# A change to a kernel

A Trainium2 kernel in raw Bass. Each change is traced through the code before it is run; then its result is given, and at the end why.

## The inputs

From the reference program:

~~~python
D_MODEL = 1024
BATCH = 1
SEQ = 128
DEPTH = 2
DEC_BATCH = 1
DEC_SEQ = 512
PAST_LEN = 256
GRID_W = 64
HEAD_DIM = 64
N_Q_HEADS = 8
N_KV_HEADS = 2
GQA_GROUP = N_Q_HEADS // N_KV_HEADS
ATTN_WIDTH = N_Q_HEADS * HEAD_DIM
KV_WIDTH = N_KV_HEADS * HEAD_DIM
CONV_WIDTH = D_MODEL // 2
CONV_K = 3
POOL_WIDTH = D_MODEL // 2
POOL_WINDOWS = (2, 4, 8, 16)
POOL_GROUP = POOL_WIDTH // len(POOL_WINDOWS)
MIX_WIDTH = CONV_WIDTH + ATTN_WIDTH
EVEN_IN = 3 * CONV_WIDTH + ATTN_WIDTH + 2 * KV_WIDTH
ODD_IN = ATTN_WIDTH + 2 * KV_WIDTH + POOL_WIDTH
EVEN_SPLITS = (CONV_WIDTH, 2 * CONV_WIDTH, 3 * CONV_WIDTH, 3 * CONV_WIDTH + ATTN_WIDTH, 3 * CONV_WIDTH + ATTN_WIDTH + KV_WIDTH)
ODD_SPLITS = (ATTN_WIDTH, ATTN_WIDTH + KV_WIDTH, ATTN_WIDTH + 2 * KV_WIDTH)
Q_BLOCK = 128
WINDOW = 128
D_FF = 2816
N_EXPERTS = 8
TOP_K = 2
D_FF_EXPERT = 1024
ROPE_THETA = 10000.0
EPS = 1e-6
N_EVEN = (DEPTH + 1) // 2
N_ODD = DEPTH // 2
kernel_name = 'hybrid_flow_prefix_trunk'
~~~

The reference program's inputs, by name, type and shape:

~~~text
x_prompt: float32 [1, 128, 1024]
x_sample: float32 [1, 512, 1024]
cache_k: float32 [1, 2, 2, 256, 64]
cache_v: float32 [1, 2, 2, 256, 64]
c: float32 [1, 1024]
c_ctx: float32 [1024]
norm1: float32 [2, 1024]
norm2: float32 [2, 1024]
w_mod: float32 [2, 1024, 6144]
b_mod: float32 [2, 6144]
ev_w_in: float32 [1, 1024, 2304]
ev_conv: float32 [1, 3, 512]
ev_q_norm: float32 [1, 64]
ev_k_norm: float32 [1, 64]
ev_w_out: float32 [1, 1024, 1024]
od_w_in: float32 [1, 1024, 1280]
od_q_norm: float32 [1, 64]
od_k_norm: float32 [1, 64]
od_sink: float32 [1, 8]
od_pool_w: float32 [1, 4, 128, 128]
od_pool_scale: float32 [1, 512]
od_w_out: float32 [1, 1024, 1024]
ffn_w1: float32 [1, 1024, 2816]
ffn_w3: float32 [1, 1024, 2816]
ffn_w2: float32 [1, 2816, 1024]
moe_router: float32 [1, 1024, 8]
moe_router_b: float32 [1, 8]
moe_w1: float32 [1, 8, 1024, 1024]
moe_w3: float32 [1, 8, 1024, 1024]
moe_w2: float32 [1, 8, 1024, 1024]
~~~

## The kernel

This version passes the check below. Parts that the changes do not touch are left out, as marked.

~~~python
from contextlib import ExitStack
import concourse.bass as bass
from concourse import mybir
F32 = mybir.dt.float32
F32R = mybir.dt.float32r
I32 = mybir.dt.int32
U32 = mybir.dt.uint32
ALU = mybir.AluOpType
ACT = mybir.ActivationFunctionType
AX = mybir.AxisListType.X
P = 128
D = 1024
KT = D // P
LAT, CTX = 512, 128
TOK = LAT + CTX
TT = TOK // P
HALF = TOK // 2
PAST = 256
HD = 64
SCALE = HD ** -0.5
EPS = 1e-6
NMOD = 6 * D // P
SLAB = 256
NE = 8
MOD_FIRST = 16
SHIFT_PARTS = ((0, 2), (2, 2), (4, 2), (6, 1), (7, 1))
CAP = 192
SLOT_TILES = ((0, P), (P, CAP - P))
SMALL = P
MORE = -(-(TOK - CAP) // SMALL)
ROUNDS = 1 + MORE
NMORE = MORE * NE
MAX_MORE = (2 * TOK - 2 * (CAP - SMALL)) // SMALL
MAX_ITEMS = NE + MAX_MORE
COLS = 2 * MAX_ITEMS
STEPS_OF_RANK = [CAP + SMALL * r for r in range(MORE)] + [P, -1]
NSTEPS = len(STEPS_OF_RANK)
NEXT_COL = P * COLS - 1
FFN_PARTS = (8, 8, 6)
PADW = 8 + LAT + 16 + CTX + 8
CTX0 = 8 + LAT + 16
NEG = -1e30
# ... lines 43 to 49 stand in the diff
S_FFN = 13
S_MOE = 56
T_IN = (0, 134)
T_ATT = (18, 144)
T_OUT = (58, 184)
T_FFN = 66
T_TOK = 192
T_X = T_TOK + TT
T_MOE = T_X + TT
ITEM_TILES = 16 + 2
ITEM_SLABS = 12
T_W13 = T_MOE + 2
M_NORM = (0, 2, 3, 9)
M_V = (1, 8)
M_POOL = 4
M_LOGIT, M_TURN, M_RANK = 10, 11, 12
S_QKV = (6, 2)
O_ROT = (0, 15)
O_ATT = (5, 20)
P_CONV, P_FFN, P_MOE = 0, 4, 26
_KEPT = [("bmod", 2 * NMOD), ("norm1", 2 * KT), ("norm2", 2 * KT), ("conv", 12),
         ("pscale", 4), ("gain", 4), ("sink", 8), ("rbias", NE), ("edge", 64), ("ident", P), ("ones", P)]
_MIXER = [("kc", 2 * PAST), ("vc", 2 * PAST), ("poolw", 4 * P), ("rot", P), ("heads", 2), ("mprev", P),
          ("mnext", P), ("cos", LAT), ("sin", LAT)]
_ROUTE = [("router", KT * NE), ("upper", P), ("desc", NE), ("thr", NMORE), ("cand", NMORE),
          ("lower", NMORE * NMORE), ("jidx", MAX_MORE * NMORE), ("tok", 2 * TT), ("steps", NSTEPS), ("base", NE * NSTEPS),
          ("first", NE), ("ctx", TT), ("large", NE), ("lower8", NE * NE), ("jidx8", NE * NE)]
def offsets(table):
    out, at = {}, 0
    for name, n in table:
        out[name] = (at, n)
        at += n
    return out, at
KEPT, NKEPT = offsets(_KEPT)
# ... lines 84 to 90 stand in the diff
    out = []
    for b in range(4):
        out.append([(0, PAST, None)])
        for o, mask in ((-1, 0), (0, None), (1, 1)):
            if 0 <= b + o < 4:
# ... lines 96 to 102 stand in the diff
        b = t - PAST // P
        if layer == 0 or b < 0:
            out.append((t, 0, 4, {}))
        else:
            masks = {b + o: m for o, m in ((-1, 0), (1, 1)) if 0 <= b + o < 4}
            out.append((t, max(b - 1, 0), min(b + 2, 4), masks))
    return out
def build(nc, xT_d, kept_d, mixer_d, route_d, iota_d, slots0_d, cond_d, condT_d, wsh_d, wmod_d, ws_d, y_d, newk_d, newv_d, rows_d, slots_d, gates_d):
    with ExitStack() as ctx:
        def sb(name, shape, dt=F32, scope=ctx):
            return scope.enter_context(nc.sbuf_tensor(name, shape, dt))
        def sem(name):
            return ctx.enter_context(nc.semaphore(name))
        xT = sb("xT", [P, KT, TOK])
        raw = [sb(f"raw{i}", [P, 8, SLAB]) for i in range(2)]
        w_hi = [sb(f"w_hi{i}", [P, 8, SLAB], F32R) for i in range(2)]
        w_lo = [sb(f"w_lo{i}", [P, 8, SLAB], F32R) for i in range(2)]
        modraw = [sb(f"modraw{i}", [P, D]) for i in range(2)]
        kept = sb("kept", [P, NKEPT])
        modv = sb("modv", [P, 2 * NMOD, 2])
        gainA = sb("gainA", [P, KT, 2])
        scond = sb("scond", [P, 2, D])
        tmpA = sb("tmpA", [P, 2 * PADW])
        tmpB = sb("tmpB", [P, 2 * PADW])
        def kp(name, a=0, n=None):
            at, full = KEPT[name]
            return kept[:, at + a:at + (full if n is None else a + n)]
        def tA(c, n=TOK):
            return tmpA[:, c * PADW:c * PADW + n]
        def tB(c, n=TOK):
            return tmpB[:, c * PADW:c * PADW + n]
        with ExitStack() as r:
            mod_first = [sb("mod_first0", [P, 8, D], F32, r)]
            with ExitStack() as r2:
                mod_first.append(sb("mod_first1", [P, 8, D], F32, r2))
        with ExitStack() as r:
            h_hi = sb("h_hi", [P, KT, TOK], F32R, r)
            h_lo = sb("h_lo", [P, KT, TOK], F32R, r)
        with ExitStack() as r:
            h32 = sb("h32", [P, KT, TOK], F32, r)
            x_rows = sb("x_rows", [P, TT, D], F32, r)
        with ExitStack() as r:
            sb("h_again", [P, 2 * KT * TOK], F32, r)
            with ExitStack() as r2:
                mix_hi = sb("mix_hi", [P, KT, TOK], F32R, r2)
                mix_lo = sb("mix_lo", [P, KT, TOK], F32R, r2)
                q = sb("q", [P, 4, TOK], F32, r2)
                k = sb("k", [P, TOK], F32, r2)
                v = sb("v", [P, TOK], F32, r2)
            with ExitStack() as r2:
                z_sq = sb("z_sq", [P, 2, TOK], F32, r2)
                dump_in = sb("dump_in", [P, D], F32, r2)
                sb("gap0", [P, KT * TOK - 2 * TOK - D], F32, r2)
                z_rot = sb("z_rot", [P, 2, LAT], F32, r2)
                rstd_wide = sb("rstd_wide", [P, TOK], F32, r2)
                sb("gap1", [P, KT * TOK - 2 * LAT - TOK], F32, r2)
# ... lines 159 to 205 left out
        rows, gate_rows, y = six[:, 0:2], six[:, 2:4], six[:, 4:6]
# ... lines 207 to 248 left out
        zsq_ready, sums_done, root_ready, rstd_ready, spread_done, rotated, k_hi_done = (sem(n) for n in (
            "zsq_ready", "sums_done", "root_ready", "rstd_ready", "spread_done", "rotated", "k_hi_done"))
        pooled, pool_hi, pads_zero = sem("pooled"), sem("pool_hi"), sem("pads_zero")
        pool_step, cached_ready, keys_ready, q_hi_done, q_lo_done, max_ready, max_turned, max_in, sink_in = (sem(n) for n in (
            "pool_step", "cached_ready", "keys_ready", "q_hi_done", "q_lo_done", "max_ready", "max_turned", "max_in", "sink_in"))
# ... lines 254 to 265 left out
        copied, silu_done, gated = sem("copied"), sem("silu_done"), sem("gated")
        block = ctx.enter_context(nc.Block())
        def two(a):
            return a.rearrange("p (h n) -> p h n", h=2)
        def banks(pair):
            return pair[:].rearrange("p (h n) -> p h n", h=2)[:, :, 0:HALF]
        pieces = ((0, HALF, 0), (HALF, LAT, 0), (LAT, TOK, 1))
        def at_bank(a, b):
            return slice(a, b) if b <= HALF else slice(512 + a - HALF, 512 + b - HALF)
        def tiles_after(s):
            for s0, t0 in ((S_OUT[1], T_OUT[1]), (S_IN[1], T_IN[1]), (S_FFN, T_FFN), (S_OUT[0], T_OUT[0]), (0, 0)):
                if s >= s0:
                    return t0 + 2 * (s - s0) + 2
        def half(n, it=0, step=0):
            return n // 2 + it * (step // 2)
        def taken(eng, t, it=0, step=0):
            eng.wait_ge(tile_free[t % 2], half(t, it, step) + 1)
        def items(eng):
            eng.wait_ge(routed, 1)
            return eng.value_load(item_no[0:1, MAX_ITEMS:MAX_ITEMS + 1], min_val=NE - 1, max_val=MAX_ITEMS - 1)
        def each_item(eng, last_item, item):
            with eng.Fori(0, last_item) as j:
                item(j, False)
            item(last_item, True)
        def items_by_size(eng, large, small):
            last_item = items(eng)
            n_large = eng.value_load(item_no[0:1, MAX_ITEMS + 1:MAX_ITEMS + 2], min_val=1, max_val=NE)
            with eng.Fori(0, n_large) as j:
                large(j)
            with eng.Fori(n_large, last_item) as j:
                small(j, False)
            small(last_item, True)
            return last_item
        def slabs_done(j, c):
            return j * ITEM_SLABS + (S_MOE + c + 1)
        def gathered_view(part, x):
            return g_hl[:, 4 * x:4 * x + 4, part].rearrange("p (h k) n -> p h k n", h=2)
        def gather_banks(pair):
            return two(pair[:])[:, :, 0:2 * CAP].rearrange("p h (k n) -> p h k n", k=2)
        def hidden_parts(c, m):
            pair, at = pp[m], 512 * (c % 2)
            return pair[:, at:at + CAP], pair[:, at + CAP:at + 2 * CAP]
        def out_bank(m, sl, n):
            return (popr, pm)[n % 2][0:m, 512 * sl:512 * sl + SLAB]
        def turned_bank(i):
            return popr[:, 512 * (i % 2):512 * (i % 2) + SLAB]
        def norm_row(n):
            return (q[:, 0], q[:, 1], k[:], q[:, 2], q[:, 3])[n]
        def norm_tile(l, n):
            return T_IN[l] + 2 * S_QKV[l] + (0, 1, 2, 4, 5)[n]
        def unit_rows(u):
            g = u % 2
# ... lines 318 to 346 stand in the diff
            sp.dma_start(condT[:], condT_d).then_inc(condT_in, 16)
            def load_scale(b):
                sp.dma_start(mod_first[0][:, 2 * b:2 * b + 2], wmod_d[KT + 2 * b:KT + 2 * b + 2].rearrange("t p k -> p t k")
                             ).then_inc(mod_first_in[b], 16)
            def load_shift(b):
                at, n = SHIFT_PARTS[b]
                sp.dma_start(mod_first[1][:, at:at + n], wsh_d[:, at:at + n]).then_inc(sh_in[b], 16)
            def load_x(b):
                sp.dma_start(xT[:, 4 * b:4 * b + 4], xT_d[:, 4 * b:4 * b + 4]).then_inc(x_halves[b], 16)
            load_shift(0)
            sp.dma_start(scond[:], cond_d).then_inc(cond_in, 16)
            load_scale(0)
            load_shift(1)
            load_scale(1)
            load_x(0)
            load_scale(2)
            load_shift(2)
            load_x(1)
            load_scale(3)
            sp.dma_start(raw[0][:], ws_d[0].rearrange("p (k n) -> p k n", k=8)).then_inc(slab_in[0], 16)
            load_shift(3)
            load_shift(4)
            sp.dma_start(raw[1][:], ws_d[1].rearrange("p (k n) -> p k n", k=8)).then_inc(slab_in[1], 16)
            sp.dma_start(mixer[:], mixer_d).then_inc(mixer_in, 16)
            with sp.Fori(1, S_MOE // 2) as i:
                for c in range(2):
                    sp.wait_ge(w_lo_done, i * 2 + (c - 1))
                    sp.dma_start(raw[c][:], ws_d[bass.ds(i * 2 + c, 1)].rearrange("a p (k n) -> (a p) k n", k=8)
                                 ).then_inc(slab_in[c], 16)
            for c in range(2):
                sp.wait_ge(w_lo_done, S_MOE - 1 + c)
                sp.dma_start(raw[c][:], ws_d[S_MOE + c].rearrange("p (k n) -> p k n", k=8)).then_inc(slab_in[c], 16)
            sp.wait_ge(mod_kept, 5)
            sp.dma_start(raw[3][:], ws_d[S_MOE + 3].rearrange("p (k n) -> p k n", k=8)).then_inc(slab_in[3], 16)
            for t in range(TT):
                taken(sp, T_TOK + t)
                sp.dma_start(rows_d[t * P:(t + 1) * P], tok[:, t]).then_inc(rows_out, 16)
            sp.wait_ge(tile_done, T_X)
            sp.dma_start(raw[2][:], ws_d[S_MOE + 2].rearrange("p (k n) -> p k n", k=8)).then_inc(slab_in[2], 16)
            for t in range(TT):
                taken(sp, T_X + t)
                sp.dma_start(y_d[t * P:(t + 1) * P], x_rows[:, t]).then_inc(x_out, 16)
            for sl in range(2):
                sp.dma_start(y_d[TOK + sl * P:TOK + (sl + 1) * P], x_rows[:, sl]).then_inc(x_out, 16)
            sp.wait_ge(meta_out, 16 * 2 * TT)
            sp.dma_start(slots[:], slots_d.rearrange("(p c) n -> p c n", c=COLS)).then_inc(slots_in, 16)
            last_item = items(sp)
            def load(j, c, e):
                sp.wait_ge(w_lo_done, slabs_done(j, c - 4))
                c %= ITEM_SLABS
                sp.dma_start(raw[c % 4][:], ws_d[bass.ds(e * ITEM_SLABS + (S_MOE + c), 1)].rearrange("a p (k n) -> (a p) k n", k=8)
                             ).then_inc(slab_in[c % 4], 16)
            def item(j, last):
                e = sp.value_load(item_no[0:1, bass.ds(j, 1)], min_val=0, max_val=NE - 1)
                for c in range(4, ITEM_SLABS):
                    load(j, c, e)
                if not last:
                    e = sp.value_load(item_no[0:1, bass.ds(j + 1, 1)], min_val=0, max_val=NE - 1)
# ... lines 405 to 410 left out
        def _(pool):
# ... lines 412 to 429 left out
            def load_mods(a, b):
                with pool.Fori(a, b) as i:
                    for c in range(2):
                        pool.wait_ge(mod_used, i * 4 + 2 * (MOD_FIRST + c - 1))
                        pool.dma_start(modraw[c][:], wmod_d[bass.ds(i * 2 + (MOD_FIRST + c), 1)].rearrange("a p k -> (a p) k")
                                       ).then_inc(mod_in[c], 16)
            def attention(l):
# ... lines 437 to 439 left out
                for g in range(2):
                    rows, others = unit_rows(g)
                    kc = mx("kc", l * PAST, PAST)[rows]
                    alone(G.tensor_copy(keysA[g][rows, 0:PAST], kc))
                    alone(G.tensor_copy(keysB[g][0:HD, 0:PAST], kc))
                    alone(G.tensor_tensor(keysA[g][others, 0:PAST], kc, keysA[g][rows, 0:PAST].bitcast(F32), ALU.subtract))
                    alone(G.memset(keysB[g][HD:HD + 1].bitcast(F32), -1.0))
                    alone(G.memset(vals[g][:, :, others], 1.0))
                    alone(G.tensor_copy(vals[g][:, 0:PAST // P, rows],
                                        mx("vc", l * PAST, PAST).rearrange("p (t n) -> p t n", n=P)[:, :, rows]))
                    alone(G.memset(den_row[HD:HD + 1, g, others], 1.0))
                    G.memset(den_row[HD:HD + 1, g, rows], 0.0).then_inc(out_kept, 1)
                    pool.wait_ge(out_kept, (UNITS + 2) * l + g + 1)
# ... lines 453 to 456 left out
                def unit(u, nu, i):
                    n, out = UNITS * l + u + 1, blocks(att_out(u)[unit_rows(u)[0]])
                    pool.wait_ge(out_ready, i * 2 + n)
                    pool.wait_ge(out_kept, i * 2 + ((UNITS + 2) * l + u + 2))
                    G.tensor_copy(unit_mix(mix_hi, u, i), out).then_inc(out_hi_done, 1)
                    pool.wait_ge(out_hi_done, i * 2 + n)
                    G.tensor_tensor(unit_mix(mix_lo, u, i), out, unit_mix(mix_hi, u, i).bitcast(F32), ALU.subtract
                                    ).then_inc(out_kept, 1)
                units(pool, unit)
# ... lines 466 to 490 left out
            def gather(j):
                for sl, (_, n) in enumerate(SLOT_TILES):
                    pool.indirect_dma_start(rows[0:n, sl], None, rows_d, bass.IndirectOffsetOnAxis(ap=from_row[0:n, sl:sl + 1], axis=0)
                                            ).then_inc(rows_in, 16)
            def item(j, last):
# ... lines 496 to 505 left out
                for sl, (_, n) in enumerate(SLOT_TILES):
                    pool.indirect_dma_start(y_d, bass.IndirectOffsetOnAxis(ap=to_row[0:n, sl:sl + 1], axis=0), y[0:n, sl], None,
# ... lines 508 to 514 left out
            for c in range(2):
                for t in range(TT):
                    pool.indirect_dma_start(slots_d, bass.IndirectOffsetOnAxis(ap=slot_no[:, c * TT + t:c * TT + t + 1], axis=0),
# ... lines 518 to 525 left out
        def _(pe):
# ... lines 527 to 537 left out
            def slab(s, t, b_hi, b_lo, n=TOK, kk=KT, it=0, sstep=0, tstep=0, ready=None, order=range(KT), late=None, hook=None):
                if ready is not None:
                    outs = [tile_slot(t + c, it, tstep) for c in range(2)]
                    pe.wait_ge(w_lo_done, s + 1)
                    for n_k, kt in enumerate(order):
                        ready(kt)
                        for c in range(2):
                            w = (slice(None), kt, slice(c * P, c * P + P))
# ... lines 546 to 549 left out
                for c in range(2):
# ... lines 551 to 554 left out
                    for kt in range(kk):
                        if late is not None and c == 0 and kt >= kk - 2:
                            pe.wait_ge(prod_lo, late - kk + kt + 1)
                        w = (slice(None), kt, slice(c * P, c * P + P))
# ... lines 559 to 612 left out
            def rstd_out(n):
                pe.wait_ge(tok_rstd_wide, n + 1)
                for t in range(TT):
                    at = slice(t * P, (t + 1) * P)
                    last = mm(popr[:, at], tB(0)[:, at], ident, start=True, stop=True)
                last.then_inc(tok_rstd_out, 1)
            def project_in(l):
# ... lines 620 to 631 left out
                parts = ({(1, 0): (sums, 0), (1, 1): (spread_out, 0)},
                         {(0, 0): (sums, 1), (0, 1): (spread_out, 1), (1, 0): (sums, 2), (1, 1): (spread_out, 2)},
                         {(1, 0): (sums, 3), (1, 1): (spread_out, 3)})
                for n in range(3):
                    def hook(c, h):
                        if l == 1 and n == 2 and (c, h) == (0, 1):
                            pool_product(3)
                        if (c, h) in parts[n]:
                            do, x = parts[n][c, h]
# ... lines 641 to 644 left out
            def sums(l, n):
                if 5 * l + n:
                    pe.wait_ge(rotated, 5 * l + n)
# ... lines 648 to 652 left out
                mm(po, mx("rot"), norm_row(n)[:, 0:LAT], start=True, stop=True).then_inc(po_done, 1)
            def spread_out(l, n):
                pe.wait_ge(rstd_ready, 5 * l + n + 1)
                pe.wait_ge(po_free, O_ROT[l] + n + 1)
                for t in range(TT):
                    last = mm(po[:, t * P:(t + 1) * P] if t < LAT // P else prow[:, P:2 * P],
                              rstd_wide[:, t * P:(t + 1) * P], ident, start=True, stop=True)
                last.then_inc(spread_done, 1)
            def pool_product(g):
# ... lines 662 to 664 left out
                for a, b, x in pieces:
                    at = a + (8 if x == 0 else CTX0 - LAT)
# ... lines 667 to 677 left out
            def attention(l):
                pe.wait_ge(cached_ready, l + 1)
                pe.wait_ge(keys_ready, 2 * l + 2)
                pe.wait_ge(rotated, 5 * l + 5)
                pe.wait_ge(pm_free, M_V[l] + 1)
                def max_scores(u, b, i):
                    if b == 0:
                        pe.wait_ge(q_hi_done, i * 4 + 2 * (UNITS * l + u + 1))
# ... lines 686 to 693 left out
                def turn_max(u, i):
                    pe.wait_ge(max_ready, i * 2 + (UNITS * l + u + 1))
                    if l or u:
                        pe.wait_ge(max_in, i * 2 + (UNITS * l + u))
# ... lines 698 to 700 left out
                def scores(u, k, i):
                    t, b0, b1, masks = attn_tiles(l, u)[k]
                    x = key_step(l, u, k)
                    at, keys = slice(b0 * P, b1 * P), slice(t * P, (t + 1) * P)
# ... lines 705 to 707 left out
                    if k == 0:
                        pe.wait_ge(q_lo_done, i * 2 + (UNITS * l + u + 1))
                    mm(bank[:, at], keysA[u % 2][:, keys], qA[u % 2][:, at], start=True, stop=False)
                    if k == 0:
                        pe.wait_ge(max_in, i * 2 + (UNITS * l + u + 1))
# ... lines 713 to 716 left out
                def values(u, k, i):
# ... lines 718 to 726 left out
                    at = slice(b0 * P, b1 * P)
                    mm(po[:, at], vals[u % 2][:, t], probs[x % 3][:, at], start=k == 0 and l == 0, stop=k == len(tiles) - 1
                       ).then_inc(values_done, 1)
                def unit(u, nu, i):
                    n = len(attn_tiles(l, u))
                    for k in range(max(n, 5)):
                        if k < n:
                            scores(u, k, i)
                            if k:
                                values(u, k - 1, i)
                        if nu is not None and 1 <= k <= 4:
                            max_scores(nu, k - 1, i)
                    if nu is not None:
                        turn_max(nu, i)
                    values(u, n - 1, i)
# ... lines 742 to 744 left out
                units(pe, unit)
            def project_out(l):
# ... lines 747 to 750 left out
                def attended(kt):
                    if kt == 0:
                        pe.wait_ge(out_kept, (UNITS + 2) * (l + 1))
# ... lines 754 to 806 left out
            def experts():
# ... lines 808 to 813 left out
                def gather(j, x, t):
                    out = tile_slot(t, j, ITEM_TILES)
                    for kt in range(4):
                        at = kt // 2 * 512 + kt % 2 * CAP
                        for sl, (s0, n) in enumerate(SLOT_TILES):
                            last = nc.tensor.transpose(out[:, at + s0:at + s0 + n], rows[0:n, sl, (4 * x + kt) * P:(4 * x + kt + 1) * P],
                                                       ident[0:n, 0:n])
                    last.then_inc(tile_done, 1)
                def gather_small(j, x, t):
                    out = tile_slot(t, j, ITEM_TILES)
                    for kt in range(4):
                        at = kt // 2 * 512 + kt % 2 * CAP
                        last = nc.tensor.transpose(out[:, at:at + SMALL], rows[:, 0, (4 * x + kt) * P:(4 * x + kt + 1) * P], ident)
# ... lines 827 to 872 left out
                def large_item(j):
                    for c in range(8):
                        for m in range(2):
# ... lines 876 to 886 left out
                            for kt in range(KT):
                                a = (slice(None), kt, slice(m * P, m * P + P))
# ... lines 889 to 898 left out
                    for n in range(4):
# ... lines 900 to 903 left out
                        for sl, (s0, m) in enumerate(SLOT_TILES):
                            if n >= 2:
                                pe.wait_ge(y_kept, j * 8 + (2 * n - 3 + sl))
                            for f in range(8):
                                if n == 0 and sl == 0 and f >= 6:
                                    pe.wait_ge(prod_lo, j * 8 + (P_MOE + f + 1))
                                a = (slice(None), f, slice(s0, s0 + m))
# ... lines 911 to 940 left out
        def _(act):
# ... lines 942 to 954 left out
            def norm(n):
# ... lines 956 to 976 left out
                for kt in range(KT):
                    act.wait_ge(scaled, KT * n + kt + 1)
                    for x, (a, b) in enumerate(((0, LAT), (LAT, TOK))):
# ... lines 980 to 984 left out
            def project_in(l):
                s, t = S_IN[l], T_IN[l]
                if l == 1:
                    act.wait_ge(pads_zero, 2)
                    for n in range(2):
                        hi(s + 1)
                        for c in range(2):
# ... lines 992 to 995 left out
                            for a, b, x in pieces:
                                at = a + (8 if x == 0 else CTX0 - LAT)
# ... lines 998 to 1017 left out
                hi(s + 2)
                if l == 1:
                    pool_hi_part(1)
                square_root(l, 1)
                keep_norm_tile(l, 2)
                square_root(l, 2)
                copy_tile(t + 3, v[:])
                hi(s + 3)
                if l == 1:
                    pool_hi_part(2)
                keep_norm_tile(l, 3)
                if l == 1:
                    pool_hi_part(3)
                square_root(l, 3)
                keep_norm_tile(l, 4)
            def keep_norm_tile(l, n):
                t = norm_tile(l, n)
                act.wait_ge(tile_done, t + 1)
                if n >= 2:
                    act.wait_ge(sums_done, 5 * l + n - 1)
                A(two(z_sq[:, n % 2]), banks(pp[t % 2]), ACT.Square, scale=HD ** -0.5).then_inc(zsq_ready, 1)
                A(two(norm_row(n)), banks(pp[t % 2]), ACT.Copy, scale=kp("gain", 2 * l + (n == 2), 1)).then_inc(tile_free[t % 2], 1)
            def square_root(l, n):
                act.wait_ge(sums_done, 5 * l + n + 1)
                A(root[:].rearrange("p t h -> p (t h)"), prow[:, 0:2 * TT], ACT.Sqrt, bias=eps[:]).then_inc(root_ready, 1)
            def pool_hi_part(g):
                act.wait_ge(pm_done, M_POOL + g + 1)
                A(two(mix_hi[:, 4 + g]), banks(pm), ACT.Copy, scale=kp("pscale", g, 1)).then_inc(pool_hi, 1)
            def qk_norm(l):
                act.wait_ge(tile_done, T_ATT[l])
                act.wait_ge(rotated, 5 * l + 3)
                def key_copies(g):
                    rows, _ = unit_rows(g)
                    A(keysA[g][rows, PAST:KEYS], k[rows], ACT.Copy).then_inc(k_hi_done, 1)
                    return A(keysB[g][0:HD, PAST:KEYS], k[rows], ACT.Copy)
                key_copies(0)
                square_root(l, 4)
                key_copies(1).then_inc(keys_ready, 1)
                act.wait_ge(pm_done, M_V[l] + 1)
                for g in range(2):
                    rows, _ = unit_rows(g)
                    last = A(vals[g][:, PAST // P:, rows], pm[:, 0:TOK].rearrange("p (t n) -> p t n", n=P)[:, :, rows], ACT.Copy)
                last.then_inc(pm_free, 1)
                act.dma_start(newk_d[l], k[:, LAT:TOK]).then_inc(kv_out, 16)
                act.dma_start(newv_d[l], v[:, LAT:TOK]).then_inc(kv_out, 16)
            def attention(l):
                def q_hi(u, i):
                    for half_rows in (slice(0, HD), slice(HD, P)):
                        A(blocks(qA[u % 2][half_rows]), unit_q(u, i), ACT.Copy).then_inc(q_hi_done, 1)
                def max_row(u, i):
                    act.wait_ge(max_turned, i * 2 + (UNITS * l + u + 1))
                    row = qB[u % 2][HD:HD + 1]
# ... lines 1070 to 1076 stand in the diff
                                     bias=sinkcur[HD:HD + 1, u % 2, b:b + 1], scale=-SCALE)
                        last.then_inc(sink_in, 1)
                def exps(u, k, i):
                    _, b0, b1, _ = attn_tiles(l, u)[k]
                    x = key_step(l, u, k)
                    act.wait_ge(scores_done, i * 12 + (x + 1))
                    if x >= 3 and k >= 3:
                        act.wait_ge(values_done, i * 12 + (x - 2))
                    A(probs[x % 3][:, b0 * P:b1 * P], pm[:, x % 2 * 512 + b0 * P:x % 2 * 512 + b1 * P], ACT.Exp, scale=SCALE
                      ).then_inc(exp_done, 1)
                def unit(u, nu, i):
                    for k in range(len(attn_tiles(l, u))):
                        exps(u, k, i)
                        if nu is not None and k == 0:
                            q_hi(nu, i)
                    if nu is not None:
                        max_row(nu, i)
                    last = key_step(l, u, len(attn_tiles(l, u)) - 1)
                    act.wait_ge(values_done, i * 12 + (last + 1))
                    act.wait_ge(out_kept, i * 2 + ((UNITS + 2) * l + u + 1))
                    A(att_out(u), po, ACT.Copy).then_inc(po_free, 1)
                q_hi(0, 0)
                max_row(0, 0)
                act.wait_ge(rotated, 5 * l + 5)
                units(act, unit)
            def project_out(l):
                hi(S_OUT[l] + 1)
                for n in range(1, 4):
                    if S_OUT[l] + n + 1 < S_MOE:
                        hi(S_OUT[l] + n + 1)
                    squares(2 * l + 1, 2 * n - 2, 2 * n - 1)
            def ffn():
                act.wait_ge(kv_out, 32)
                s, t, p = S_FFN, T_FFN, P_FFN
                for hidden in FFN_PARTS:
                    hi(s + 1)
                    with act.Fori(0, hidden // 2) as i:
                        for c in range(2):
                            act.wait_ge(tile_done, i * 4 + (t + c + 1))
                            A(two(tA(c)), banks(pp[(t + c) % 2]), ACT.Silu).then_inc(tile_free[(t + c) % 2], 1)
                        hi(s + 2, i, 2, 4)
                        for c in range(2):
                            taken(act, t + 2 + c, i, 4)
                            A(fh_hi[:, bass.ds(i * 2 + c, 1)], tB(c).unsqueeze(1), ACT.Copy).then_inc(prod_hi, 1)
                        hi(s + 3, i, 2, 4)
                    s, t, p = s + hidden, t + 2 * hidden, p + hidden
                    for n in range(1, 4):
                        hi(s + n + 1)
                        if hidden == FFN_PARTS[-1]:
                            squares(2, 2 * n - 2, 2 * n - 1)
                    s, t = s + 4, t + 8
            def routing():
                act.wait_ge(pm_done, M_LOGIT + 1)
                A(two(tB(1))[0:NE], banks(pm)[0:NE], ACT.Copy).then_inc(pm_free, 1)
                for t in range(TT):
                    act.wait_ge(tile_done, T_TOK + t + 1)
                    A(tok[:, t], pp[(T_TOK + t) % 2][:, :], ACT.Copy).then_inc(tile_free[(T_TOK + t) % 2], 1)
                act.wait_ge(gap_ready, 1)
                A(rc[:, 4, 0:TT], rc[:, 4, 0:TT], ACT.Exp).then_inc(gap_exp, 1)
                for t in range(TT):
                    act.wait_ge(tile_done, T_X + t + 1)
                    A(x_rows[:, t], pp[(T_X + t) % 2][:, :], ACT.Copy).then_inc(tile_free[(T_X + t) % 2], 1)
            def hi_item(j, c):
                c0 = c % ITEM_SLABS
                before = (28, 28, 0, 0)[c0 % 4]
                act.wait_ge(slab_in[c0 % 4], j * 48 + 16 * (before + c // 4 + 1))
                A(w_hi[c0 % 3][:], raw[c0 % 4][:], ACT.Copy).then_inc(w_hi_done, 1)
            def experts():
                def turned(x, t, j):
                    act.wait_ge(tile_done, j * ITEM_TILES + (t + 1))
                    A(gathered_view(0, x), gather_banks(pp[t % 2]), ACT.Copy).then_inc(g_hi_done, 1)
                def small_item(j, last):
                    def hidden_hi(i):
                        act.wait_ge(e_turned, j * 4 + (i + 1))
                        A(e_hi[:, 2 * i:2 * i + 2, 0:SMALL], turned_bank(i).rearrange("p (m n) -> p m n", m=2), ACT.Copy).then_inc(prod_hi, 2)
                    for i in range(4):
                        t = T_W13 + 4 * i
                        if i:
# ... lines 1155 to 1243 left out
        def _(dve):
# ... lines 1245 to 1260 left out
            def dot(w, n, at, prod=None):
                for x in range(2):
                    if n or x:
                        dve.wait_ge(mod_used, at * 2 + (2 * n + x))
                    V.scalar_tensor_tensor((dump if prod is None else prod)[:], w, 1.0, scond[:, x], ALU.mult, ALU.mult,
                                           accum_out=modv[:, bass.ds(at + n, 1), x:x + 1].rearrange("p a c -> p (a c)")
# ... lines 1267 to 1278 left out
            def norm(n):
# ... lines 1280 to 1298 left out
                def scale(kt):
                    if kt >= 2:
                        dve.wait_ge(h_hi_done if n == 3 else h_ready, KT * n + kt - 1)
                    for x, (a, b) in enumerate(((0, LAT), (LAT, TOK))):
# ... lines 1303 to 1306 left out
                for kt in range(KT):
# ... lines 1308 to 1312 left out
                    for x, (a, b) in enumerate(((0, LAT), (LAT, TOK))):
# ... lines 1314 to 1316 left out
            def conv(n):
# ... lines 1318 to 1329 left out
                for c in range(2):
# ... lines 1331 to 1334 left out
                    for a, b in ((0, LAT), (LAT, TOK)):
# ... lines 1336 to 1343 left out
            def pool_tile(g):
# ... lines 1345 to 1355 left out
                for x0, n in ((8, LAT), (CTX0, CTX)):
# ... lines 1357 to 1385 left out
                pool_tile(1)
                lo(s + 1)
                pool_lo(0)
                rotate(l, 0)
                pool_tile(2)
                lo(s + 2)
                pool_lo(1)
                for n in (1, 2):
                    rotate(l, n)
                pool_tile(3)
                lo(s + 3)
                pool_lo(2)
                pool_lo(3)
                rotate(l, 3)
            def rotate(l, n):
                z, (a, b) = norm_row(n), (z_rot[:, x] for x in range(2))
                dve.wait_ge(root_ready, 5 * l + n + 1)
                step(V.reciprocal(rstd[:], root[:]))
                V.tensor_copy(rstd_wide[:].rearrange("p (x n) -> p x n", n=HD),
                              rstd[:].rearrange("p t h -> p (t h)").unsqueeze(2).to_broadcast([P, 2 * TT, HD])).then_inc(rstd_ready, 1)
                dve.wait_ge(po_done, 5 * l + n + 1)
                V.tensor_tensor(b, po, mx("sin"), ALU.mult).then_inc(po_free, 1)
                step(V.tensor_tensor(a, z[:, 0:LAT], mx("cos"), ALU.mult))
                step(V.tensor_tensor(a, a, b, ALU.add))
                dve.wait_ge(spread_done, 5 * l + n + 1)
                V.tensor_tensor(z[:, 0:LAT], a, po, ALU.mult)
                V.tensor_tensor(z[:, LAT:TOK], z[:, LAT:TOK], prow[:, P:2 * P], ALU.mult).then_inc(rotated, 1)
            def qk_norm(l):
                rotate(l, 4)
                for g in range(2):
                    rows, others = unit_rows(g)
                    dve.wait_ge(k_hi_done, 2 * l + g + 1)
                    last = V.tensor_tensor(keysA[g][others, PAST:KEYS], k[rows], keysA[g][rows, PAST:KEYS].bitcast(F32), ALU.subtract)
                last.then_inc(keys_ready, 1)
            def attention(l):
                dve.wait_ge(rotated, 5 * l + 5)
                def q_lo(u, i):
                    rows, _ = unit_rows(u)
                    dve.wait_ge(q_hi_done, i * 4 + 2 * (UNITS * l + u + 1))
                    V.tensor_tensor(blocks(qB[u % 2][0:HD]), unit_q(u, i), blocks(qA[u % 2][rows]).bitcast(F32), ALU.subtract
                                    ).then_inc(q_lo_done, 1)
                def maxima(u, i):
                    for b in range(4):
                        t = T_ATT[l] + 4 * u + b
                        n = sum(x[1] for x in attn_blocks(l, u)[b])
                        dve.wait_ge(tile_done, i * 8 + (t + 1))
                        V.tensor_reduce(rowmax[:, u % 2, b:b + 1], pp[t % 2][:, 0:n], AX, ALU.max).then_inc(tile_free[t % 2], 1)
                def keep_maxima(u, i):
                    for b in (2, 3):
                        taken(dve, T_ATT[l] + 4 * u + b, i, 8)
                    if l == 0:
# ... lines 1437 to 1443 stand in the diff
                def out(u, i):
                    rows, others = unit_rows(u)
                    dve.wait_ge(po_free, i * 2 + (O_ATT[l] + u + 1))
                    V.reciprocal(spread[rows, 0:512], att_out(u)[others]).then_inc(inverse_done, 1)
                    dve.wait_ge(inverse_done, i * 2 + (UNITS * l + u + 1))
                    V.tensor_tensor(att_out(u)[rows], att_out(u)[rows], spread[rows, 0:512], ALU.mult).then_inc(out_ready, 1)
                def prepare(u, i):
                    q_lo(u, i)
                    maxima(u, i)
# ... lines 1453 to 1463 stand in the diff
            def add_tile(t, d, gate, it=0, tstep=0, dyn=None):
                dve.wait_ge(tile_done, it * tstep + (t + 1))
                for a, b, x in pieces:
                    last = V.scalar_tensor_tensor(xT[:, d, a:b], pp[t % 2][:, at_bank(a, b)], modv[:, gate + d, x:x + 1], xT[:, d, a:b],
                                                  ALU.mult, ALU.add)
                last.then_inc(tile_free[t % 2], 1)
            def project_out(l):
                dve.wait_ge(po_free, O_ATT[l] + UNITS)
                for n in range(4):
                    s = S_OUT[l] + n
                    if s + 1 < S_MOE:
                        lo(s + 1)
                    if l == 0:
                        mods(32 + 2 * n, 2)
                    for c in range(2):
                        add_tile(T_OUT[l] + 2 * n + c, 2 * n + c, NMOD * l + 16)
            def ffn():
                s, t, p, m = S_FFN, T_FFN, P_FFN, 40
                for part, hidden in enumerate(FFN_PARTS):
                    spare = 1 if part == 0 else 2
                    with dve.Fori(0, hidden // 2) as i:
                        lo(s + 1, i, 2)
                        mods(m, spare, i, 2 * spare)
                        lo(s + 2, i, 2)
                        mods(m + spare, spare, i, 2 * spare)
                        for c in range(2):
                            taken(dve, t + c, i, 4)
                            dve.wait_ge(tile_done, i * 4 + (t + 2 + c + 1))
                            V.tensor_tensor(two(tB(c)), banks(pp[(t + c) % 2]), two(tA(c)), ALU.mult).then_inc(tile_free[(t + c) % 2], 1)
                        for c in range(2):
                            dve.wait_ge(prod_hi, i * 2 + (p + c + 1))
                            at = (slice(None), bass.ds(i * 2 + c, 1))
                            V.tensor_tensor(fh_lo[at], tB(c).unsqueeze(1), fh_hi[at].bitcast(F32), ALU.subtract).then_inc(prod_lo, 1)
                    s, t, p, m = s + hidden, t + 2 * hidden, p + hidden, m + spare * hidden
                    if part == 0:
                        keep_mods(40, 8)
                    spare = 1 if part == 2 else 2
                    for n in range(4):
                        lo(s + 1)
                        mods(m, spare)
                        for c in range(2):
                            add_tile(t + c, 2 * n + c, 40)
                        s, t, m = s + 1, t + 2, m + spare
            def lo_item(j, c):
                c0 = c % ITEM_SLABS
                dve.wait_ge(w_hi_done, slabs_done(j, c))
                V.tensor_tensor(w_lo[c0 % 3][:], raw[c0 % 4][:], w_hi[c0 % 3][:].bitcast(F32), ALU.subtract).then_inc(w_lo_done, 1)
            def routing():
                def row(i):
                    return rt[:, i].rearrange("p (t e) -> p t e", e=NE)
                def col(i):
# ... lines 1515 to 1605 left out
            def experts():
                def keep_from(j):
                    V.tensor_copy(from_row[:].unsqueeze(2), slots[:, bass.ds(j * 2, 2), 0:1].bitcast(U32)).then_inc(from_kept, 1)
                def keep_to(j, parts):
                    dve.wait_ge(pool_moved, j * 32 + 16)
                    V.tensor_copy(to_row[:].unsqueeze(2), slots[:, bass.ds(j * 2, 2), 1:2].bitcast(U32))
                    V.tensor_copy(gslot[:].unsqueeze(2), slots[:, bass.ds(j * 2, 2), 2:3])
                    for sl, (_, m) in enumerate(parts):
                        last = V.scalar_tensor_tensor(gate_rows[0:m, sl], modraw[1][0:m],
                                                      slots[0:m, bass.ds(j * 2 + sl, 1), 3:4].rearrange("p a b -> p (a b)"),
                                                      modraw[0][0:m], ALU.mult, ALU.add)
                    last.then_inc(to_kept, 1)
                def keep_out(j, n):
                    for sl, (_, m) in enumerate(SLOT_TILES):
                        dve.wait_ge(out_done, j * 8 + (2 * n + sl + 1))
                        at = slice(n * SLAB, (n + 1) * SLAB)
# ... lines 1622 to 1627 left out
                def small_item(j, last):
                    def hidden_lo(i):
                        dve.wait_ge(prod_hi, j * 8 + (P_MOE + 2 * i + 2))
                        at = (slice(None), slice(2 * i, 2 * i + 2), slice(0, SMALL))
# ... lines 1632 to 1647 left out
                    for n in range(4):
# ... lines 1649 to 1656 left out
                        at = slice(n * SLAB, (n + 1) * SLAB)
# ... lines 1658 to 1663 left out
                def hidden_lo(j, i, parts=(0, 1)):
                    for m in parts:
# ... lines 1666 to 1731 left out
def shape_constants():
# ... lines 1733 to 1744 left out
    rows = np.repeat(np.arange(LAT // 64, dtype=f), 64)
    cols = np.tile(np.arange(64, dtype=f), LAT // 64)
    inv = f(10000.0) ** (-np.arange(HD // 4, dtype=f) / f(HD // 4))
    ang = np.stack([rows[:, None] * inv, cols[:, None] * inv], axis=1)
# ... lines 1749 to 1761 left out
    wide = {
# ... lines 1763 to 1767 left out
        "ctx": np.arange(TT) >= LAT // P, "large": np.where(np.arange(NE) == 0, -1, SMALL),
# ... lines 1769 to 1777 left out
def lay_out(x):
# ... lines 1779 to 1792 left out
    parts = [slabs(w[:, n * SLAB:(n + 1) * SLAB]) for n in range(2) for w in (xa, cg, bg)]
# ... lines 1794 to 1796 left out
    parts += queries_and_keys(ev, 1536)
    eo, oo = x["ev_w_out"][0], x["od_w_out"][0]
    parts.append(slabs(np.concatenate([eo[512 + heads], eo[0:512]])))
    w1, w3, w2 = x["ffn_w1"][0], x["ffn_w3"][0], x["ffn_w2"][0]
    at = 0
    for hidden in FFN_PARTS:
        for n in range(hidden // 2):
            c = slice(at + n * SLAB, at + (n + 1) * SLAB)
            parts += [slabs(w1[:, c]), slabs(w3[:, c])]
        parts.append(slabs(w2[at:at + hidden * P]))
        at += hidden * P
    parts += [slabs(od[:, 768:1280])] + queries_and_keys(od, 0)
    parts.append(slabs(np.concatenate([oo[heads], oo[512:]])))
    for e in range(NE):
        a, b = slabs(x["moe_w1"][0, e]), slabs(x["moe_w3"][0, e])
        parts += [np.stack([a, b], axis=1).reshape(8, P, -1), slabs(x["moe_w2"][0, e])]
    ws = np.concatenate(parts)
# ... lines 1814 to 1822 left out
    def rows(a):
# ... lines 1824 to 1826 left out
    data = {
# ... lines 1828 to 1830 left out
        "sink": rows(x["od_sink"]), "rbias": rows(x["moe_router_b"]), "kc": kc, "vc": vc,
# ... lines 1832 to 1839 left out
def kernel(**inputs):
# ... lines 1841 to 1858 left out
    return (np.ascontiguousarray(y[None, LAT:]), np.ascontiguousarray(y[None, :LAT]),
            np.ascontiguousarray(new_k), np.ascontiguousarray(new_v))
~~~

## The check

Each version is built for the chip and then run in the instruction-level simulator with its race detector on. The run must end, and the outputs must be finite and agree with the reference within bounds. A version can fail by a data race, a semaphore race, a deadlock, NaN or inf, wrong values, a read of memory that it has not written, or a refusal by the build. The simulator fills memory that was never written with NaN and refuses most reads of bytes that still belong to an earlier tile.

## Change 1, to the kernel above

~~~diff
--- before.py
+++ after.py
@@ -43,7 +43,7 @@
 KEYS = PAST + TOK
 KEY_TILES = KEYS // P
 UNITS = 10
-CTX_UNITS = 8
+CTX_UNITS = 2
 STEPS = 8 * 6 + 2
 S_IN = (0, 47)
 S_OUT = (9, 52)
@@ -84,7 +84,7 @@
 MIXER, NMIXER = offsets(_MIXER)
 ROUTE, NROUTE = offsets(_ROUTE)
 def attn_blocks(layer, u):
-    if u >= CTX_UNITS:
+    if u < CTX_UNITS:
         return [[(PAST + LAT, CTX, None)]] * 4
     if layer == 0:
         return [[(0, 512, None), (512, 256, None)]] * 4
@@ -96,7 +96,7 @@
                 out[b].append((PAST + (b + o) * P, P, mask))
     return out
 def attn_tiles(layer, u):
-    if u >= CTX_UNITS:
+    if u < CTX_UNITS:
         return [((PAST + LAT) // P, 0, 4, {})]
     out = []
     for t in range((PAST + LAT) // P):
@@ -318,29 +318,31 @@
             return slice(g * HD, g * HD + HD), slice((1 - g) * HD, (1 - g) * HD + HD)
         def unit_q(u, i):
             rows, _ = unit_rows(u)
-            if u >= CTX_UNITS:
+            if u < CTX_UNITS:
                 return q[rows, :, LAT:TOK]
-            return q[rows, bass.ds(i + u // 2, 1), 0:LAT].rearrange("p a (b n) -> p (a b) n", b=4)
+            return q[rows, bass.ds(i + (u - CTX_UNITS) // 2, 1), 0:LAT].rearrange("p a (b n) -> p (a b) n", b=4)
         def unit_mix(buf, u, i):
             rows, _ = unit_rows(u)
-            if u >= CTX_UNITS:
+            if u < CTX_UNITS:
                 return buf[rows, 0:4, LAT:TOK]
-            return buf[rows, bass.ds(i + u // 2, 1), 0:LAT].rearrange("p a (b n) -> p (a b) n", b=4)
+            return buf[rows, bass.ds(i + (u - CTX_UNITS) // 2, 1), 0:LAT].rearrange("p a (b n) -> p (a b) n", b=4)
         def blocks(a):
             return a.rearrange("p (b n) -> p b n", b=4)
         def att_out(u):
             return tB(u % 2, 512)
         def units(eng, unit):
+            for u in range(CTX_UNITS):
+                unit(u, u + 1, 0)
             with eng.Fori(0, 3) as i:
-                unit(0, 1, i)
-                unit(1, 2, i)
-            for u in range(6, UNITS):
+                for u in range(CTX_UNITS, CTX_UNITS + 2):
+                    unit(u, u + 1, i)
+            for u in range(CTX_UNITS + 6, UNITS):
                 unit(u, u + 1 if u + 1 < UNITS else None, 0)
         def head(u, i):
             g = u % 2
-            return slice(4 * g, 4 * g + 4) if u >= CTX_UNITS else bass.ds(i + (4 * g + u // 2), 1)
+            return slice(4 * g, 4 * g + 4) if u < CTX_UNITS else bass.ds(i + (4 * g + (u - CTX_UNITS) // 2), 1)
         def key_step(l, u, k=0):
-            return STEPS * l + (6 * u + k if u <= CTX_UNITS else 6 * CTX_UNITS + u - CTX_UNITS + k)
+            return STEPS * l + (u + k if u < CTX_UNITS else CTX_UNITS + 6 * (u - CTX_UNITS) + k)
         @block.sync
         def _(sp):
             sp.dma_start(kept[:], kept_d).then_inc(kept_in, 16)
@@ -1070,7 +1072,7 @@
                     A(row, prow[0:1, :], ACT.Copy).then_inc(max_in, 1)
                     if l == 1:
                         act.wait_ge(max_in, i * 2 + (UNITS * l + u + 1))
-                        parts = 4 if u >= CTX_UNITS else 1
+                        parts = 4 if u < CTX_UNITS else 1
                         for b in range(parts):
                             at = slice(b * 512 // parts, (b + 1) * 512 // parts)
                             last = A(tA(u % 2, 512)[HD:HD + 1, at], row[:, at].bitcast(F32), ACT.Exp,
@@ -1437,7 +1439,7 @@
                         V.tensor_copy(rowmax_r[:, u % 2], rowmax[:, u % 2]).then_inc(max_ready, 1)
                         return
                     own, scaled_own = (a[:, head(u, i)] for a in (kp("sink"), sink8))
-                    if u < CTX_UNITS:
+                    if u >= CTX_UNITS:
                         own, scaled_own = own.to_broadcast([P, 4]), scaled_own.to_broadcast([P, 4])
                     V.tensor_copy(sinkcur[:, u % 2], own)
                     V.tensor_tensor(rowmax_r[:, u % 2], rowmax[:, u % 2], scaled_own, ALU.max).then_inc(max_ready, 1)
@@ -1453,11 +1455,14 @@
                     keep_maxima(u, i)
                 for u in range(3):
                     prepare(u, 0)
+                for u in range(CTX_UNITS):
+                    out(u, 0)
+                    prepare(u + 3, 0)
                 with dve.Fori(0, 2) as i:
-                    for u in range(2):
+                    for u in range(CTX_UNITS, CTX_UNITS + 2):
                         out(u, i)
                         prepare(u + 3, i)
-                for u in range(4, UNITS):
+                for u in range(CTX_UNITS + 4, UNITS):
                     out(u, 0)
                     if u + 3 < UNITS:
                         prepare(u + 3, 0)
~~~

### Trace

1. The diff, hunk by hunk.
   - `CTX_UNITS` goes from 8 to 2 and now counts the leading context units.
   - `attn_blocks` and `attn_tiles` flip the test, so units 0 and 1 are context.
   - `unit_q` and `unit_mix` flip too. The latent index becomes `i + (u - CTX_UNITS) // 2`. They touch `q`, `mix_hi` and `mix_lo`.
   - `units` runs 0 and 1 straight, loops 2 and 3 three times, then runs 8 and 9.
   - `head` and `key_step` are renumbered. They feed the sink columns, the `pm` banks and `probs`.
   - `max_row` flips `parts` (`tA`, `sinkcur`), and `keep_maxima` flips the broadcast.
   - The DVE attention schedule gains a straight block for units 0 and 1, and its loop now covers 2 and 3.

2. Are all units visited once? In `units`, 0 and 1 run with nu = 1 and 2. The loop with i = 0, 1, 2 covers (2,3), (4,5), (6,7), and unit(3, 4, 2) prepares unit 8. The tail starts at 8 and runs 8 and 9, the last with nu = None. That is ten units, matching `UNITS`. For unit 4 (u = 2, i = 1), q tile 1 + 0 = 1. For unit 9, (9-2)//2 = 3. Indices stay within 0 to 3.

3. Does the step count fit? `key_step(0,0)` = 0, `key_step(0,1)` = 1, `key_step(0,2)` = 2, `key_step(0,3)` = 8, and `key_step(0,9,5)` = 2 + 42 + 5 = 49. `STEPS` is 50. One loop trip adds 12 steps, which keeps x % 2 and x % 3, so the static bank and `probs` choices hold. Unit 4 starts at 14 = 2 + 12. This agrees with `i * 12` in the `scores_done` and `values_done` waits.

4. Can DVE disagree with the others? It prepares 0, 1, 2. It then does out 0, prepare 3, out 1, prepare 4. With i = 0 it does out 2, prepare 5, out 3, prepare 6. With i = 1 it covers out 4, prepare 7, out 5, prepare 8. The tail does out 6, prepare 9, then out 7, 8, 9. Each unit is met once. The tile number for prepare(6, 1) is `T_ATT + 24 + 8`, which is unit 8's, `T_ATT + 32`. The head there is 1 + 4g + 2 = 4g + 3, correct.

5. Does reuse of `probs` stay guarded when a one-tile unit comes first? Unit 2 uses x = 2, 3, 4 at k = 0, 1, 2 with no `values_done` wait inside `exps`. Slot 3 % 3 = 0 was last read by unit 0's values. The end of unit 0 on ACT waits `values_done` for 1, and unit 1's end waits for 2. Slots 0 and 1 are thus free. At k = 3, x = 5, the wait is for 3, the values of x = 2. Closed.

6. Can the new order deadlock on `att_out`? ACT unit 2 waits `out_kept` for 3 in layer 0: two from the setup and one from unit 0. Unit 0's increment needs DVE out 0, which follows prepare 2. Prepare 2 needs `q_hi(2)`, issued by ACT in unit 1 before the end of that unit. PE unit 1 with n = 1 still runs k = 1 to 4 for the maxima of unit 2, because of `max(n, 5)`. No cycle appears in the printed waits.

7. Is `qA` or `qB` overwritten early? `q_hi(nu)` follows `exps(u, 0)`, and all exponentials of u - 1 precede it on ACT, so the scores of u - 1, which share `qA[nu % 2]`, are complete. `q_lo(nu)` waits for `q_hi_done`. The same chain covers `rowmax_r` and `sinkcur`: `max_row(nu - 2)` precedes `q_hi(nu)`.

8. Which q bytes does the first unit now read, and are they finished? ACT opens attention with `q_hi(0, 0)`, then `max_row(0, 0)`, and only then `act.wait_ge(rotated, 5 * l + 5)`. Before the change, unit 0 read `q[rows, 0, 0:LAT]`, which `rotate(l, 0)` finishes at `rotated` = 5l + 1. Now `unit_q(0, 0)` returns `q[rows, :, LAT:TOK]`, that is all four tiles, columns 512 to 639. By `norm_row`, `q[:, 2]` is n = 3 and `q[:, 3]` is n = 4.

9. Who writes `q[:, 3, LAT:TOK]` last? DVE in `rotate(l, 4)`: `V.tensor_tensor(z[:, LAT:TOK], z[:, LAT:TOK], prow[:, P:2 * P], ALU.mult).then_inc(rotated, 1)`, which brings `rotated` to 5l + 5. ACT has waited directly only for 5l + 3, in `qk_norm`. In layer 0 that is 3, while the read needs 5.

10. Do ACT's other waits cover it indirectly? `square_root(l, 4)` waits `sums_done` 5l + 5, and PE's `sums(l, 4)` waits `rotated` 5l + 4. That covers tile 2, correcting any suspicion about n = 3. It does not cover n = 4, because `rotate(l, 4)` starts with `dve.wait_ge(root_ready, 5 * l + n + 1)`, and that root is signalled by the very `square_root(l, 4)` on ACT. After it ACT does `key_copies(1)`, waits `pm_done` for `M_V[l] + 1`, copies the values, issues two DMAs and runs `q_hi`. None of these waits on DVE.

11. Could `pm_done` at `M_V` carry the order through PE? The PE lines that turn V are left out. The printed PE wait on `rotated` for 5l + 5 stands at the head of PE `attention`, whose next line waits `pm_free` for `M_V[l] + 1`, ACT's release after that V copy. A V product gated on 5l + 5 beforehand would make that PE wait redundant. The printed code shows no such gate, and it also places ACT's own wait for 5l + 5 after `q_hi(0, 0)`. `spread_done` 5l + 5 alone would not help either, since the DVE multiply follows it.

12. What follows in time? DVE after `root_ready` runs a reciprocal, the wide copy, three 512-column operations, a PE spread and the multiplies. ACT has two key copies, two value copies and two DMA issues. The Trainium skill says engines run in parallel and synchronize only through semaphores, and that unsynced access to the same memory is a hazard. The ACT read and the DVE write of `q[:, 3, 512:640]` are unordered. The bytes were already written by `keep_norm_tile`, so no NaN is read. The stale case gives unnormalised queries.

13. Weighing: the renumbering, loop offsets and slot reuse close. The early `q_hi(0, 0)`, placed ahead of the wait for `rotated` 5l + 5, now reads a tile that DVE finishes only at that count. The race should be reported already in layer 0, before any value comparison. The remaining doubt is a hidden PE wait before the V turn. The forecast is a data race on `q`.

Verdict before the run: it fails with a data race (chance of passing: 6 in 100).

### Result

The version failed with a data race.

~~~text
RaceCondition: Single-core race (core 0)
READ(q) without proper synchronization with prior op WRITE(q) which is Activation instruction #63, but this READ is only synchronized with Activation instructions through #62.
Prior Instruction I-7113 : ACT Activation out=[dt.float32@q_set+1920:[[2560, 128], [1, 640]]] in=[dt.float32@pp1_set:[[1024, 128], [512, 2], [1, 320]], 0, dt.float32@kept_set+144:[[484, 128], [1, 1]], 0] func=ActivationFunctionType.Copy  update:S[tile_free1]++1
Current Instruction I-7127 : ACT Activation out=[dt.float32r@qA0_set:[[512, 64], [1, 512]]] in=[dt.float32@q_set+512:[[2560, 64], [640, 4], [1, 128]], 0, 1, 0] func=ActivationFunctionType.Copy  update:S[q_hi_done]++1
~~~

## Trying a fix

Steps 8 to 11 found it: `q_hi(0, 0)` precedes ACT's wait for `rotated` 5l + 5. I-7127 reads all four q tiles; I-7113 is ACT's own write of tile 3 (offset 1920), earlier than DVE's write named there. The wait must come first and covers both writes.

~~~diff
--- before.py
+++ after.py
@@ -1098,7 +1098,7 @@
                     act.wait_ge(out_kept, i * 2 + ((UNITS + 2) * l + u + 1))
                     A(att_out(u), po, ACT.Copy).then_inc(po_free, 1)
+                act.wait_ge(rotated, 5 * l + 5)
                 q_hi(0, 0)
                 max_row(0, 0)
-                act.wait_ge(rotated, 5 * l + 5)
                 units(act, unit)
             def project_out(l):
~~~

The wait follows `rotate(l, 4)`, which itself follows `square_root(l, 4)` and so ACT's write of tile 3. That rotation needs nothing from ACT's attention, and PE attention already waits for the same count before it can supply `max_row`, so no cycle is added. The remaining doubt is a left-out PE wait or a bank guard that assumed long units first; the renumbered steps otherwise close, so a pass is likely. Chance of passing: 80 in 100.

The patched version passed the check.

The pass confirms that ACT's wait for `rotated` 5l + 5, placed before `q_hi(0, 0)`, cures the fault; the patched version was not run on a chip. The patch gives up the overlap of `q_hi(0, 0)` with `rotate(l, 4)`, which the new first unit cannot have, since it reads tile 3. The reordering stays whole. `max_row(0, 0)` loses nothing, as PE attention already waited for that count.

## Why change 1 failed

The deciding rule comes from the message: a read needs a semaphore path from the earlier write, on the same engine too, where an explicit drain also serves. In the passing kernel unit 0 read tile 0 alone, columns 0 to 511, finished at 5l + 1 and covered by the wait for 5l + 3.

A chip could be harmed, depending on timing. Nothing orders the DVE write with the ACT read, and the Trainium skill's overview says engines synchronize only through semaphores. No chip run shows it.

The trace in hindsight. The forecast was right. Steps 8 to 10 decided it. The trace named the DVE write of `rotate(l, 4)`, while the message names an earlier write of the same tile, ACT's Copy; one missing wait explains both.

Step 12 goes too far in "The bytes were already written by `keep_norm_tile`, so no NaN is read": that write is the one reported as unordered with the read.

Step 11 rested on left-out PE lines. The message settles its doubt, since a V product gated on `rotated` 5l + 5 would have ordered the Copy too. The patched version passed, so the renumbering and slot reuse of steps 2 to 7 hold in the simulator.

To carry over. When a reordering changes which unit runs first, recheck the prologue reads that stand ahead of a wait: list every tile the new first read covers, and for each the last write on every engine, the reader's own included.
